# A change to a kernel

A Trainium2 kernel in Tile. Each change is traced through the code before it is run; then its result is given, and at the end why.

## The inputs

From the reference program:

~~~python
D_MODEL = 1024
BATCH = 1
SEQ = 1024
DEPTH = 2
DEC_BATCH = 8
DEC_SEQ = 8
PAST_LEN = 256
PAGE_SIZE = 128
N_A_LAYERS = DEPTH // 2
N_B_LAYERS = DEPTH - N_A_LAYERS
SSM_GROUP = 16
N_GROUPS = D_MODEL // SSM_GROUP
SSM_STATE = 64
SSM_CHUNK = 128
DT_MIN = 1e-3
DT_MAX = 1e-1
N_HEADS = 8
HEAD_DIM = 64
V_DIM = 2 * HEAD_DIM
QK_WIDTH = N_HEADS * 2 * HEAD_DIM
V_WIDTH = N_HEADS * V_DIM
D_FF = 2816
CONV_W = 3
Q_BLOCK = 128
NORM_EPS = 1e-6
kernel_name = 'yoco_s5_diffattn_convffn_step'
~~~

The reference program's inputs, by name, type and shape:

~~~text
x_prompt: float32 [1, 1024, 1024]
x_sample: float32 [8, 8, 1024]
state_ssm_re: float32 [1, 8, 64, 64]
state_ssm_im: float32 [1, 8, 64, 64]
state_conv: float32 [2, 8, 2, 5632]
cache_k: float32 [20, 128, 8, 128]
cache_v: float32 [20, 128, 8, 128]
page_table: int32 [8, 2]
a_pre_g: float32 [1, 1024]
a_post_g: float32 [1, 1024]
ssm_lam_re: float32 [1, 64, 64]
ssm_lam_im: float32 [1, 64, 64]
ssm_log_dt: float32 [1, 64]
ssm_b_re: float32 [1, 64, 64, 16]
ssm_b_im: float32 [1, 64, 64, 16]
ssm_c_re: float32 [1, 64, 16, 64]
ssm_c_im: float32 [1, 64, 16, 64]
ssm_d: float32 [1, 1024]
glu_w: float32 [1, 1024, 2048]
kv_norm_g: float32 [1024]
w_k: float32 [1024, 1024]
w_v: float32 [1024, 1024]
b_pre_g: float32 [1, 1024]
b_post_g: float32 [1, 1024]
w_q: float32 [1, 1024, 1024]
lam_q1: float32 [1, 64]
lam_k1: float32 [1, 64]
lam_q2: float32 [1, 64]
lam_k2: float32 [1, 64]
sub_g: float32 [1, 128]
w_o: float32 [1, 1024, 1024]
f_pre_g: float32 [2, 1024]
f_post_g: float32 [2, 1024]
w_up: float32 [2, 1024, 5632]
conv_w: float32 [2, 3, 5632]
conv_b: float32 [2, 5632]
w_down: float32 [2, 2816, 1024]
~~~

## The kernel

This version passes the check below. Parts that the changes do not touch are left out, as marked.

~~~python
import math
from contextlib import ExitStack
import concourse.bass as bass
import concourse.tile as tile
from concourse import mybir
from concourse.bass import ds, ts
from concourse.masks import make_identity
from concourse._compat import with_exitstack
F32 = mybir.dt.float32
BF16 = mybir.dt.bfloat16
F32R = mybir.dt.float32r
I32 = mybir.dt.int32
AF = mybir.ActivationFunctionType
ALU = mybir.AluOpType
AX = mybir.AxisListType
PSUM = bass.MemoryType.PSUM
DRAM = bass.MemoryType.DRAM
P = 128
D = 1024
KT = D // P
SEQ = 1024
NB = 8
NQ = 8
TS = NB * NQ
T = SEQ + TS
NTT = SEQ // P
G = 64
C = 16
S = 64
L = 8
NCH = SEQ // L
NU = NCH + NB
FF = 2816
F2 = 2 * FF
NF = FF // P
NH = 8
HD = 64
VD = 128
PAST = 256
EPS = 1e-6
LAM_INIT = 0.8 - 0.6 * math.exp(-0.3 * 1)
MAGIC = 12582912.0
RSQ_MAGIC = float(0x5F3759DF - (1 << 22) - (1 << 30))
TWO_PI = 6.283185
HALF_PI = 1.5707963
TG = SEQ + 10 * NB
def bc(ap, axis, n):
    a = ap.unsqueeze(axis)
    shp = list(a.shape)
    shp[axis] = n
    return a.broadcast_to(shp)
def consts():
    import numpy as np
    r = np.arange(P)
    h, j, q = r // 16, (r // 8) % 2, r % 8
    rows = np.stack([8.0 * 2.0 ** -(h + 1.0), q, j == 0, j == 1], axis=1).astype(np.float32)
    sel = ((h * NQ + q)[:, None] == np.arange(NH * NQ)[None, :]).astype(np.float32)
    return {"c_rows": rows, "c_sel": sel}
@with_exitstack
def trunk_kernel(ctx, tc, I, O):
    nc = tc.nc
    V = nc.vector
    A = nc.scalar
    PE = nc.tensor
    GP = nc.gpsimd
    uid = [0]
    def nm(s):
        uid[0] += 1
        return f"{s}_{uid[0]}"
    cpool = ctx.enter_context(tc.tile_pool(name="cpool", bufs=1))
    pspool = ctx.enter_context(tc.tile_pool(name="pspool", bufs=1, space=PSUM))
    dpool = ctx.enter_context(tc.tile_pool(name="dpool", bufs=1, space=DRAM))
    xpool = ctx.enter_context(tc.tile_pool(name="xpool", bufs=1, side="right"))
    def psum(tag="mm"):
        return pspool.tile([P, 512], F32, tag=tag, name=nm(tag), bufs=5 if tag == "mm" else 3)
    def psum_t():
        return psum("tr")
    def ctile(shape, tag, dtype=F32):
        return cpool.tile(shape, dtype, tag=tag, name=tag)
    ident = ctile([P, P], "ident")
    make_identity(nc, ident)
    halfpi = ctile([P, 1], "halfpi")
    V.memset(halfpi, HALF_PI)
    x1d = dpool.tile([T, D], F32, tag="x1d", name="x1d")
    zsd = dpool.tile([24, 96, P], F32, tag="zsd", name="zsd")
    def flat(t, n=512):
        return t[:, 0:n]
    def rstd_from(pool, ss, n, parts, tag, n_mean=D, bufs=None):
        kw = {"bufs": bufs} if bufs else {}
        v = pool.tile([P, n], F32, tag=tag + "v", name=nm("rv"), **kw)
        s = pool.tile([P, n], F32, tag=tag + "s", name=nm("rs"), **kw)
        r = pool.tile([P, n], F32, tag=tag + "r", name=nm("rr"), **kw)
        p = slice(0, parts)
        V.tensor_scalar(v[p], ss, -0.5 / n_mean, -0.5 * EPS, op0=ALU.mult, op1=ALU.add)
        V.tensor_scalar(r[p].bitcast(I32), v[p].bitcast(I32), -0.5, RSQ_MAGIC, op0=ALU.mult, op1=ALU.add)
        for _ in range(3):
            if n == 1:
                V.scalar_tensor_tensor(s[p], r[p], r[p], v[p], op0=ALU.mult, op1=ALU.mult)
            else:
                V.tensor_tensor(s[p], r[p], r[p], ALU.mult)
                V.tensor_tensor(s[p], s[p], v[p], ALU.mult)
            V.scalar_tensor_tensor(r[p], s[p], 1.5, r[p], op0=ALU.add, op1=ALU.mult)
        return r
    xh = xpool.tile([P, KT, T], F32R, tag="xT_hi", name="xT_hi")
    xl = xpool.tile([P, KT, T], F32R, tag="xT_lo", name="xT_lo")
    def split_evac(hi_ap, lo_ap, ps_ap, scale=None):
        if scale is None:
            A.copy(hi_ap, ps_ap)
            V.tensor_tensor(lo_ap, ps_ap, hi_ap.bitcast(F32), ALU.subtract)
        else:
            A.mul(hi_ap, ps_ap, scale)
            V.scalar_tensor_tensor(lo_ap, ps_ap, scale, hi_ap.bitcast(F32), op0=ALU.mult, op1=ALU.subtract)
    def pexp(pool, out, x, shape, tag):
        def pt(shp, t, dtype=F32):
            return pool.tile(shp, dtype, tag=t, name=nm(t))
        xc = pt(shape, tag + "xc")
        n = pt(shape, tag + "n")
        f = pt(shape, tag + "f")
        q = pt(shape, tag + "q")
        p2 = pt(shape, tag + "p2", I32)
        V.tensor_scalar(xc, x, -87.0, 88.0, op0=ALU.max, op1=ALU.min)
        V.tensor_scalar(n, xc, 1.4426950408889634, MAGIC, op0=ALU.mult, op1=ALU.add)
        V.tensor_scalar(n, n, MAGIC, None, op0=ALU.subtract)
        V.scalar_tensor_tensor(f, n, -0.693359375, xc, op0=ALU.mult, op1=ALU.add)
        V.scalar_tensor_tensor(f, n, 2.1219444005469058e-4, f, op0=ALU.mult, op1=ALU.add)
        V.tensor_scalar(q, f, 1.0 / 5040, None, op0=ALU.mult)
        for cf in (1.0 / 720, 1.0 / 120, 1.0 / 24, 1.0 / 6, 0.5, 1.0):
            V.scalar_tensor_tensor(q, q, cf, f, op0=ALU.add, op1=ALU.mult)
        V.tensor_scalar(p2, n, 127.0, 8388608.0, op0=ALU.add, op1=ALU.mult)
        V.scalar_tensor_tensor(out, q, 1.0, p2.bitcast(F32), op0=ALU.add, op1=ALU.mult)
    def s5(then):
        with ExitStack() as c5:
            c5l = ExitStack()
            small = c5.enter_context(tc.tile_pool(name="s5small", bufs=1, side="right"))
            keep = c5l.enter_context(tc.tile_pool(name="s5keep", bufs=1))
            def kt_(shape, tag):
                return (keep if tag in ("Dt", "Yt") else small).tile(shape, F32, tag=tag, name=tag)
            xp = I["x_prompt"][0].rearrange("(k j) d -> k j d", j=L)
            xq = I["x_sample"]
            xsd = dpool.tile([TS, D], F32, tag="xsd", name="xsd")
            def smp(w):
                gw = P // NB * C
                return xsd[:, w * gw : (w + 1) * gw].rearrange("(b j) (g c) -> g b j c", j=L, c=C)
# ... lines 144 to 150 left out
            PH = kt_([P, 4, 8], "PH")
# ... lines 152 to 158 left out
            with tc.tile_pool(name="s5prep", bufs=1, reuse_waits="tile") as pr:
                def pt(shape, tag, dtype=F32):
                    return pr.tile(shape, dtype, tag=tag, name=tag)
# ... lines 162 to 176 left out
                xj = [pr.tile([P, D], F32, tag="xj", name=nm("xj"), bufs=4) for _ in range(4)]
# ... lines 178 to 185 left out
                s1 = pt([TS, 1], "s1")
                A.activation(sq[0:TS], xs, AF.Square, accum_out=s1)
                ss = pt([P, L], "ss")
                for j in range(L):
                    if j >= 4:
                        xj.append(pr.tile([P, D], F32, tag="xj", name=nm("xj"), bufs=4))
                        nc.sync.dma_start(xj[j], xp[:, j])
                    A.activation(sq, xj[j], AF.Square, accum_out=ss[:, j : j + 1])
                for s, h_ in enumerate(("state_ssm_re", "state_ssm_im")):
                    nc.sync.dma_start(ht[:, :, s, :], I[h_][0].rearrange("(q b) g p -> (b g) q p", b=2))
                r = rstd_from(pr, s1, 1, TS, "r1")
                A.mul(xs, xs, r[0:TS])
                nc.sync.dma_start(xsd, xs)
# ... lines 199 to 211 left out
                V.tensor_scalar(th, li, dt_, None, op0=ALU.mult)
                ph = pt([G, S], "ph")
                tn = pt([G, S], "tn")
                V.tensor_scalar(tn, th, 0.15915494309189535, MAGIC, op0=ALU.mult, op1=ALU.add)
                V.tensor_scalar(tn, tn, MAGIC, None, op0=ALU.subtract)
                V.scalar_tensor_tensor(ph, tn, -6.28125, th, op0=ALU.mult, op1=ALU.add)
                V.scalar_tensor_tensor(ph, tn, -1.9353071795864769e-3, ph, op0=ALU.mult, op1=ALU.add)
                V.tensor_scalar(ph, ph, 0.15915494309189535, None, op0=ALU.mult)
                Tm = pt([G, 10, S], "Tm")
                Tn = pt([G, 10, S], "Tn")
                ph8 = pt([G, S], "ph8")
                t8 = pt([G, S], "t8")
                GP.tensor_tensor(Tm[:, 0:9], bc(ph, 1, 9), bc(mv, 2, S), ALU.mult)
                V.tensor_scalar(t8, ph, 8.0, None, op0=ALU.mult)
                V.tensor_scalar(ph8, t8, MAGIC, None, op0=ALU.add)
                V.tensor_scalar(ph8, ph8, MAGIC, None, op0=ALU.subtract)
# ... lines 228 to 243 left out
                R = pt([G, 10, S], "R")
# ... lines 245 to 281 left out
                NT = pt([G, 4, L, 2, S], "NT")
# ... lines 283 to 301 left out
                EX = pt([G, 4, 2, S], "EX")
                for h in range(2):
# ... lines 304 to 306 left out
                    GP.tensor_copy(EX[:, 3, h], ph8[q])
                r = rstd_from(pr, ss, L, P, "r")
                GP.tensor_copy(rs, r)
                btv = bt.rearrange("g s p c -> g (s p) c")
# ... lines 311 to 359 left out
            bp = c5l.enter_context(tc.tile_pool(name="s5blk", bufs=2, reuse_waits="tile"))
            up = c5l.enter_context(tc.tile_pool(name="s5unit", bufs=2, reuse_waits="tile"))
            BG = 8
            NBK = G // BG
            NE = NCH + 1
# ... lines 365 to 367 left out
            def bt_(tag, bufs=None):
                return bp.tile([P, BG, P], F32, tag=tag, name=nm(tag), **({"bufs": bufs} if bufs else {}))
            M1s = [bt_(f"M1{i}", 1) for i in range(2)]
            Rs = [up.tile([P, 3, NE], F32, tag=f"R{i}", name=f"R{i}", bufs=1) for i in range(3)]
# ... lines 372 to 403 left out
            def load(b):
                zk = bp.tile([P, L, P], F32, tag="zk", name=nm("zk"), bufs=3)
                nc.sync.dma_start(zk, xp[:, :, b * P : (b + 1) * P])
                blocks[b] = [zk]
            def scale(b):
                xg = bt_("xg")
                zk = blocks[b][0]
                blocks[b].append(xg)
                for j in range(L):
                    A.mul(v4(xg)[:, :, j], zk[:, j].rearrange("p (g c) -> p g c", c=C), rs[:, j : j + 1])
                    if j % 4 == 3:
                        yield
            def tables(b):
                gs = slice(b * BG, (b + 1) * BG)
                def tb(w):
                    return Dt[:, w, :, gs].rearrange("p j g -> p g j").unsqueeze(3).broadcast_to([P, BG, L, C])
                def yb(w):
                    return Yt[:, w, gs].unsqueeze(2).broadcast_to([P, BG, L, C])
# ... lines 422 to 437 left out
            def lags(b):
# ... lines 439 to 448 left out
                dd = bp.tile([C, BG, C], F32, tag="dd", name=nm("dd"), bufs=1)
# ... lines 450 to 454 left out
            def ut(tag, w=P, bufs=2):
                return up.tile([P, 3, w], F32, tag=tag, name=nm(tag), bufs=bufs)
# ... lines 457 to 476 left out
            def states(k):
                b, u0, nu = units[k]
                U, M2, za = live[k]
                ps, pw = psum(), psum()
                for i in range(nu):
                    PE.matmul(ps[:, i * NU : (i + 1) * NU], M2[:, i, 0:P], U[:, i], start=True, stop=True)
                for i in range(nu):
                    PE.matmul(pw[:, i * P : (i + 1) * P], M2[:, i, 64 : 64 + P], U[:, i, NB:NU], start=True, stop=True)
                live[k] = U, za, ps, pw
            def factors(k):
                g0, nu = units[k][0] * BG + units[k][1], units[k][2]
                A.copy(Rs[k % 3][:, 0:nu, 1:NCH], bc(r8[:, g0 : g0 + nu], 2, NCH - 1))
            def scan(k):
                b, u0, nu = units[k]
                U, za, ps, pw = live[k]
                R = Rs[k % 3]
# ... lines 493 to 503 left out
                E = ut("E", NE)
# ... lines 505 to 510 left out
            def out(k):
                b, u0, nu = units[k]
                zk, xg, gn, cl, cw = blocks[b]
                M1 = M1s[b % 2]
                U, cE, sE = live.pop(k)
                g0 = b * BG + u0
                ps = psum()
                for i in range(nu):
                    o = ps[:, i * P : (i + 1) * P]
                    PE.matmul(o, U[:, i, NB:NU], M1[:, u0 + i], start=True, stop=False)
                    PE.matmul(o, cE[:, i], cl[:, u0 + i], start=False, stop=False)
                    PE.matmul(o, sE[:, i], cw[:, u0 + i], start=False, stop=True)
                pq = ps[:, 3 * P : 4 * P]
                for i in range(nu):
                    PE.matmul(pq[32 * i : 32 * i + 32, 0:P], U[:, i, 0:32], M1[:, u0 + i], start=True, stop=False,
                              skip_group_check=True)
                for i in range(nu):
                    PE.matmul(pq[32 * i : 32 * i + NB, 0:P], G0[:, :, g0 + i], cl[:, u0 + i],
                              start=False, stop=True, skip_group_check=True)
                live[k] = ps
            def gelu(k):
                b, u0, nu = units[k]
                zk, ps = blocks[b][0], live.pop(k)
                A.activation(zk[:, :, u0 * C : (u0 + nu) * C].rearrange("p t (u c) -> p u t c", c=C),
                             ps[:, 0 : nu * P].rearrange("p (u t c) -> p u t c", t=L, c=C),
                             AF.Gelu_apprx_tanh)
                zs = up.tile([P, P], F32, tag="zs", name=nm("zs"))
                A.activation(zs[0 : 32 * nu], ps[0 : 32 * nu, 3 * P : 4 * P], AF.Gelu_apprx_tanh)
                nc.sync.dma_start(zsd[k, 0 : 32 * nu], zs[0 : 32 * nu])
            def z_out(b):
                zk = blocks.pop(b)[0]
                pz = [psum_t(), psum()]
                for jh in range(2):
# ... lines 544 to 557 left out
                def run(*gs):
                    for g in gs:
                        next(g, None)
# ... lines 561 to 644 left out
    wstack = ExitStack()
    pools = {}
    ORDER = [NTT] + list(range(NTT))
    ORDER_U = [0, 3, 1, 4, 2, 5, 6, NTT, 7]
    ORDER_O = [NTT, 0, 3, 1, 4, 2, 5, 6, 7]
    def open_w():
        pools["w"] = wstack.enter_context(tc.tile_pool(name="wpool", bufs=1, reuse_waits="tile"))
    def open_dense():
        if "w" not in pools:
            open_w()
        pools["ph"] = wstack.enter_context(tc.tile_pool(name="phase", bufs=1, reuse_waits="tile"))
    def close_dense():
        wstack.close()
        pools.clear()
    NWX = 11
    def wslot(name, dtype=F32):
        c = pools["wc"] = (pools.get("wc", -1) + 1) % NWX
        return pools["w"].tile([P, 1024], dtype, tag=f"wx{c}", name=nm(name), bufs=1)
    def load_w(parts, gains=None):
        wp = pools["w"]
        raw = wp.tile([P, 1024], F32, tag="raw", name=nm("raw"), bufs=2)
        hi, lo = wslot("whi", F32R), wslot("wlo", F32R)
        for view, src in parts:
            nc.sync.dma_start(view(raw), src)
        if gains is not None:
            n = gains.shape[1]
            rv = raw.rearrange("p (n w) -> p n w", n=n)
            GP.tensor_tensor(rv, rv, bc(gains, 2, 1024 // n), ALU.mult)
        A.copy(hi, raw)
        V.tensor_tensor(lo, raw, hi.bitcast(F32), ALU.subtract)
        return hi, lo
    NACC, NGR = 14, 5
    def slot(tag, shape=None, dtype=F32):
        al = {"gx": "acc", "post": "acc", "junk": "gr"}
        shp, bufs = {"acc": ([P, 2 + SEQ + NB * 10], NACC), "gx": ([P, 4, 2 * P], NACC), "gr": ([P, 512], NGR),
                     "xr": ([P, D], 2), "junk": ([P, D], NGR), "post": ([P, D], NACC),
                     "cvo": ([P, 4, 18], 2), "cpar": ([P, 2 * NF, 20], 1), "ss": ([P, 1], 4)}[tag]
        tag = al.get(tag, tag)
        return pools["ph"].tile(shape or shp, dtype, tag=tag, name=nm(tag), bufs=bufs)
    def mm3(out, lh, ll, rh, rl, start, stop, skip=False):
        kw = {"skip_group_check": True} if skip else {}
        PE.matmul(out, lh, rh, start=start, stop=False, **kw)
        PE.matmul(out, lh, rl, start=False, stop=False, **kw)
        PE.matmul(out, ll, rh, start=False, stop=stop, **kw)
    def tokens(tt):
        return (tt * P, P) if tt < NTT else (SEQ, TS)
    def row_bcast(src):
        t = slot("post")
        nc.sync.dma_start(t, src.partition_broadcast(P))
        return t
    def square_sum(y, n):
        junk = slot("junk", dtype=BF16)
        ss = slot("ss")
        A.activation(junk[0:n], y, AF.Square, accum_out=ss[0:n])
        return ss[0:n]
    def rms_rstd(t, n):
        return rstd_from(pools["ph"], square_sum(t, n), 1, n, "n1", bufs=4)
    def tail_a(y, tt, post, xsrc, xdst, last=False):
        t0, n = tokens(tt)
        xr = slot("xr")
        nc.sync.dma_start(xr[0:n], xsrc(tt))
        halves = (slice(512, D), slice(0, 512)) if last else (slice(0, D),)
        ss = square_sum(y, n)
        for hs in halves:
            V.tensor_tensor(y[:, hs], y[:, hs], post[0:n, hs], ALU.mult)
        r = rstd_from(pools["ph"], ss, 1, n, "n1", bufs=4)
        for hs in halves:
            V.scalar_tensor_tensor(y[:, hs], y[:, hs], r[0:n], xr[0:n, hs], op0=ALU.mult, op1=ALU.add)
            nc.sync.dma_start(xdst(tt)[:, hs], y[:, hs])
    def tail_n(y, tt, gain=None):
        n = tokens(tt)[1]
        r = rms_rstd(y, n)
        if gain is None:
            A.mul(y, y, r[0:n])
        else:
            V.scalar_tensor_tensor(y, y, r[0:n], gain[0:n], op0=ALU.mult, op1=ALU.mult)
    def transposed(y, n):
        ps = psum_t()
        m = y.shape[1] // P
        for c in range(m):
            PE.transpose(ps[:, c * n : (c + 1) * n], y[:, c * P : (c + 1) * P], ident[0:n, 0:n])
        return ps[:, 0 : m * n].rearrange("p (c t) -> p c t", c=m)
    def tail_b(y, tt, scale=None):
        t0, n = tokens(tt)
        for h in range(2):
            split_evac(xh[:, 4 * h : 4 * h + 4, t0 : t0 + n], xl[:, 4 * h : 4 * h + 4, t0 : t0 + n],
                       transposed(y[:, 512 * h : 512 * h + 512], n), scale)
    HT = 384
    class Combos:
        def __init__(self):
            self.tiles = [slot("acc", [P, 3, HT], F32R) for _ in range(8)]
        def view(self, s, part, kt, n=1):
            t, a = divmod(4 * s + kt, 3)
            return self.tiles[4 * part + t][:, a : a + n]
        def rhs(self, s, kt):
            return [self.view(s, part, kt)[:, 0] for part in range(2)]
        def store(self, s, t, c0):
            k = 0
            while k < 4:
                n = min(3 - (4 * s + k) % 3, 4 - k)
                hi, lo = [self.view(s, part, k, n)[:, :, c0 : c0 + P] for part in range(2)]
                split_evac(hi, lo, t[:, k : k + n])
                k += n
        def pair(self, ya, yb, tt):
            t0 = tt * P
# ... lines 750 to 760 left out
    class Tail:
        def __init__(self):
            self.n, self.q, self.combos, self.gain, self.lag = [], [], None, None, 2
        def add(self, y, tt, *a):
            tail_a(y, tt, *a)
            self.norm()
            self.n.append((y, tt))
            if len(self.q) > self.lag:
                self.pop()
        def norm(self):
            for a in self.n:
                tail_n(*a, self.gain)
            self.q += self.n
            self.n = []
        def pop(self):
            if self.q:
                y, tt = self.q.pop(0)
                if self.combos and HT <= tt * P < 2 * HT:
                    self.combos.pair(self.first, y, tt)
                else:
                    tail_b(y, tt)
                    self.first = y
    tail = Tail()
    def x_in(tt):
        t0, n = tokens(tt)
        return I["x_prompt"][0, t0 : t0 + n] if tt < NTT else I["x_sample"].rearrange("b q d -> (b q) d")
    def x_out(tt):
        t0, n = tokens(tt)
        return O["y_prompt"][0, t0 : t0 + n] if tt < NTT else O["y_sample"].rearrange("b q d -> (b q) d")
    def x_scr(buf):
        def f(tt):
            t0, n = tokens(tt)
            return buf[t0 : t0 + n]
        return f
    def sample_pair(t=None):
        t = slot("gx", [P, KT, 2 * TS], F32R) if t is None else t
        A.copy(t[:, :, 0:TS], xh[:, :, SEQ:T].bitcast(F32))
        V.tensor_copy(t[:, :, TS : 2 * TS], xl[:, :, SEQ:T].bitcast(F32))
        return t
    def tok_mm(tt, units, xsx):
        t0, n = tokens(tt)
        ps = psum()
        for kt in range(KT):
            wh, wl = (u[:, kt % 2] for u in units[kt // 2])
            if n == P:
                mm3(ps, xh[:, kt, t0 : t0 + n], xl[:, kt, t0 : t0 + n], wh, wl, kt == 0, kt == KT - 1)
            else:
                PE.matmul(ps, xsx[:, kt], wh, start=kt == 0, stop=False)
                PE.matmul(ps, xsx[:, kt], wl, start=False, stop=kt == KT - 1)
        return ps
    def half_units(wsrc, half, gains=lambda k2: None):
        wv = wsrc.rearrange("(kt p) f -> p kt f", p=P)
        u3 = lambda t: t.rearrange("p (k f) -> p k f", f=512)
        hs = slice(half * 512, half * 512 + 512)
        units = []
        for k2 in range(KT // 2):
            hi, lo = load_w([(u3, wv[:, 2 * k2 : 2 * k2 + 2, hs])], gains(k2))
            units.append((u3(hi), u3(lo)))
        return units
    def fold_sample(dst, ps, t=None):
        t = slot("gr") if t is None else t
        A.copy(t[0:TS], ps[TS : 2 * TS])
        V.tensor_tensor(dst, ps[0:TS], t[0:TS], ALU.add)
    def glu_units(q):
        wv = I["glu_w"][0].rearrange("(kt p) f -> p kt f", p=P)
        u4 = lambda t: t.rearrange("p (k s f) -> p k s f", k=2, s=2)
        u3 = lambda t: t.rearrange("p (k f) -> p k f", k=2)
        us = []
        for k2 in range(KT // 2):
            hi, lo = load_w([(lambda r, s=s: u4(r)[:, :, s],
                              wv[:, 2 * k2 : 2 * k2 + 2, s * D + q * 256 : s * D + (q + 1) * 256])
                             for s in range(2)])
            us.append((u3(hi), u3(lo)))
        return us
    def glu(ws):
        zt = slot("acc")[0:TS, 0:D]
        zv = zt.rearrange("r (b g c) -> r b g c", g=8, c=16)
        for u in range(3):
            for j in range(min(3, 8 - 3 * u)):
                zs = zsd.rearrange("(b u) r w -> u r b w", u=3)[u, 32 * j : 32 * j + NB]
                nc.sync.dma_start(zv[:, :, 3 * u + j], zs.rearrange("s b (t c) -> (s t) b c", c=16))
        post = row_bcast(I["a_post_g"][0])
        tail.gain = row_bcast(I["f_pre_g"][0])
        ao = {}
        for q in range(4):
            if q:
                ws = glu_units(q)
            qs_ = slice(q * 256, (q + 1) * 256)
            for tt in ORDER_U:
                n = tokens(tt)[1]
                if q == 0:
                    ao[tt] = slot("acc")
                    if tt == ORDER_U[4]:
                        tail_b(zt, NTT)
                        xsx = sample_pair()
                ps = tok_mm(tt, ws, None if n == P else xsx)
                if n < P:
                    g = slot("gr")[0:n]
                    fold_sample(g, ps)
                else:
                    g = ps
                sg = slot("gr")
                A.activation(sg[0:n, 0:256], g[:, 256:512], AF.Sigmoid)
                V.tensor_tensor(ao[tt][0:n, qs_], g[:, 0:256], sg[0:n, 0:256], ALU.mult)
                if q == 3:
                    if tt == 0:
                        tail.combos = Combos()
                    y = ao[tt][0:n, 0:D]
                    tail.add(y, tt, post, x_in, x_scr(x1d))
            if q == 0:
                conv_params(0)
                lam_column(cpool)
        tail.norm()
    NPAR = 20
    NCV = 18
    LORD = (NTT, 0, 2, 4, 6)
    def conv_params(i):
        cpar = slot("cpar")
        pools["cpar"] = cpar
        for q in range(6):
            fq = min(8, 2 * NF - 8 * q)
            fs = slice(q * 8 * P, (q * 8 + fq) * P)
            rows = slot("xr")
            nc.sync.dma_start(rows[0:3, 0 : fq * P], I["conv_w"][i, :, fs])
            nc.sync.dma_start(rows[3:4, 0 : fq * P], I["conv_b"][i : i + 1, fs])
            nc.sync.dma_start(rows[4:NPAR, 0 : fq * P],
                                I["state_conv"][i].rearrange("b r f -> (b r) f")[:, fs])
            ps = psum_t()
            for f in range(fq):
                PE.transpose(ps[:, f * NPAR : (f + 1) * NPAR], rows[0:NPAR, f * P : (f + 1) * P],
                             ident[0:NPAR, 0:NPAR])
            V.tensor_copy(cpar[:, q * 8 : q * 8 + fq], ps[:, 0 : fq * NPAR].rearrange("p (f r) -> p f r", r=NPAR))
    def ffn_up(i, down):
        cp = pools["cpar"]
        tail.gain = None
        wv = I["w_up"][i].rearrange("(kt p) f -> p kt f", p=P)
        u3 = lambda t: t.rearrange("p (k f) -> p k f", f=P)
        st, cvos = {}, {}
        cb = tail.combos
        def inputs(f):
            raws, hbs = [], []
            for s in range(2):
                raw = pools["w"].tile([P, 1024], F32, tag="raw", name=nm("raw"), bufs=2)
# ... lines 904 to 918 left out
            for s in range(2):
                hb = slot("acc")
                hs = hb[:, 2 + SEQ :].rearrange("p (b r) -> p b r", r=10)
                GP.memset(hb[:, 0:2], 0.0)
                GP.tensor_copy(hs[:, :, 0:2], cp[:, s * NF + f, 4:NPAR].rearrange("p (b r) -> p b r", r=2))
                hbs.append(hb)
            st[f] = ws, hbs, []
        def prod(ps, w, k0, rhs, start):
            for k in range(4):
                rh, rl = rhs(k)
                mm3(ps[:, 0:HT], w[0][:, k0 + k], w[1][:, k0 + k], rh, rl, start and k == 0, k == 3, True)
        def x(k0, t0):
            return lambda k: (xh[:, k0 + k, t0 : t0 + HT], xl[:, k0 + k, t0 : t0 + HT])
        NAHEAD = 1
        def first(f):
# ... lines 934 to 940 left out
            if f < NAHEAD:
                prod(p1, wg, 4, x(4, 0), False)
                A.copy(hg[:, lo], v1)
                yield
            prod(p2, w12, 4, lambda k: cb.rhs(0, k), True)
            V.tensor_tensor(u2, v2, m1, ALU.add)
            prod(p3, w12, 0, x(0, HT), True)
            prod(p2, w34, 0, lambda k: cb.rhs(1, k), False)
            V.tensor_tensor(u3_, v2, m1, ALU.add)
            V.tensor_tensor(u3_, v3, u3_, ALU.add)
            if f >= NAHEAD:
                prod(p1, wg, 4, x(4, 0), False)
                A.copy(hg[:, lo], v1)
            prod(p3, w34, 4, x(4, HT), False)
            V.tensor_tensor(u2, v3, u2, ALU.add)
            yield
            prod(p2, wv_, 4, lambda k: cb.rhs(2, k), False)
            V.tensor_tensor(m1, v2, m1, ALU.add)
            yield
        def rest(f, s):
            ws, hbs, _ = st[f]
            hi, lo = ws[3 * s]
            hb = hbs[s]
            n0, wd = 2 * HT, T - 2 * HT
            hs = hb[:, 2 + SEQ :].rearrange("p (b r) -> p b r", r=10)
            ps = psum()
            for kt in range(KT):
                mm3(ps[:, 0:wd], hi[:, kt], lo[:, kt], xh[:, kt, n0:T], xl[:, kt, n0:T], kt == 0, kt == KT - 1)
            wp = SEQ - n0
            A.copy(hb[:, 2 + n0 : 2 + SEQ], ps[:, 0:wp])
            A.copy(hs[:, :, 2:10], ps[:, wp:wd].rearrange("p (b q) -> p b q", q=NQ))
        def conv(f, s):
            _, hbs, hcs = st[f]
# ... lines 974 to 977 left out
            hb = hbs[s]
            hs = hb[:, 2 + SEQ :].rearrange("p (b r) -> p b r", r=10)
            hc = slot("acc")[:, 0:TG]
            A.activation(hc, hb[:, 2 : 2 + TG], AF.Identity, bias=cp[:, ft, 3:4], scale=cp[:, ft, 2:3])
# ... lines 982 to 985 left out
            GP.tensor_copy(co[:, 0:2], hb[:, SEQ : SEQ + 2])
            GP.tensor_copy(co[:, 2:NCV].rearrange("p (b r) -> p b r", r=2), hs[:, :, 8:10])
            if s == 0:
                A.activation(hc, hc, AF.Gelu_apprx_tanh)
            hcs.append(hc)
        def outputs(f):
            hcs = st.pop(f)[2]
            V.tensor_tensor(hcs[1], hcs[0], hcs[1], ALU.mult)
            nc.sync.dma_start(gd[f, :, 0:TG], hcs[1])
            if f % 2 == 1:
                cvo = cvos.pop(f - 1)
                ps = psum_t()
                for j in range(4):
# ... lines 999 to 1008 left out
        for _ in range(3):
            next(g)
            tail.pop()
        while tail.q:
            tail.pop()
        for s in range(2):
            rest(0, s)
# ... lines 1016 to 1026 left out
    class Down:
        WOP = ("b11", "t1", "t2", "b21", "b22", "t3", "t4")
        AOP = {"b11": 0, "b21": 1, "t4": 2, "t1": 3, "t2": 4, "t3": 5, "b22": 6}
# ... lines 1030 to 1044 left out
        def weights(self, c):
# ... lines 1046 to 1053 left out
            for e in range(2):
                raw = [pools["w"].tile([P, 1024], F32, tag="raw", name=nm("raw"), bufs=2) for _ in range(2)]
# ... lines 1056 to 1075 left out
        def load(self, c, n=99):
            if c < len(self.plan):
                if c not in self.loads:
                    self.loads[c] = self.weights(c)
                for _ in range(n):
                    if next(self.loads[c], 0) == 0:
                        break
        def piece(self):
            self.np = (self.np + 1) % 10
            return self.pc[self.np] if self.np < 7 else slot("acc", dtype=F32R)[:, 0:896]
        def upto(self, k):
            while self.staged <= min(k, len(self.steps) - 1):
                self.stage(self.staged)
                self.staged += 1
        def stage(self, k):
            c, tt = self.steps[k]
            kind, f0, nf = self.plan[c]
            t0, n = tokens(tt)
            if kind == "p" or tt == NTT:
                w = n if tt < NTT else 10 * NB
# ... lines 1096 to 1133 left out
        def begin(self):
            self.load(0)
            self.upto(1)
    def ffn_down(dn, i, xsrc, xdst, norm):
        acc = {}
        post = [None]
        nch = len(dn.plan)
        def done(tt):
            n = tokens(tt)[1]
            y = acc[tt][0:n, 0:D]
            if n < P:
                u = slot("xr")
                A.copy(u[0:n], acc[tt][n : 2 * n, 0:D])
                V.tensor_tensor(y, y, u[0:n], ALU.add)
            if norm:
                tail.add(y, tt, post[0], xsrc, xdst)
            else:
                tail_a(y, tt, post[0], xsrc, xdst, tt == NTT - 1)
        def plain(k, c, tt):
            kind, f0, nf = dn.plan[c]
            n = tokens(tt)[1]
            if c == 0:
                acc[tt] = slot("acc")
            gx, ws = dn.gx.pop(k), dn.ws[c]
            pa = [psum(), psum()]
            for f in range(nf):
# ... lines 1160 to 1175 left out
        def add(tt, h, ps):
            a = acc[tt][:, h * 512 : (h + 1) * 512]
            V.tensor_tensor(a, ps, a, ALU.add)
        def sample(k, c):
            gx, ws = dn.gx.pop(k), dn.ws[c]
            def prod(ps, o, w, start):
                for e in range(2):
                    for j in range(2):
                        PE.matmul(ps, gx[:, 2 * e + o, 0 : 2 * TS], ws[e, w][j], start=start and e + j == 0,
                                  stop=e + j == 2, skip_group_check=True)
# ... lines 1186 to 1188 left out
            prod(p2, 0, "t1", True)
            prod(p2, 1, "b22", False)
            add(NTT, 1, p2)
            prod(p1, 1, "b21", False)
            add(NTT, 0, p1)
        def pair(k, c, ta):
            gx, ws = dn.gx.pop(k), dn.ws[c]
            def prod(ps, w, start):
                for e in range(2):
                    (ah, al), (wh, wl) = gx[e], ws[e, w]
                    o = dn.AOP[w]
                    mm3(ps, ah[:, o], al[:, o], wh, wl, start and e == 0, e == 1, True)
# ... lines 1201 to 1207 left out
            yield
            prod(p1, "t2", False)
            add(ta, 1, p1)
            yield
# ... lines 1212 to 1214 left out
            yield
            prod(p2, "b22", False)
            add(ta, 1, p2)
            yield
# ... lines 1219 to 1225 left out
        def flush():
            while rest:
                g, cn = rest.pop()
                next(g)
                dn.load(cn, 1)
        def finish():
            while ends:
                done(ends.pop(0))
        for k, (c, tt) in enumerate(dn.steps):
# ... lines 1235 to 1270 left out
    def lam_column(lp):
# ... lines 1272 to 1275 left out
        pr_ = lp.tile([P, 2], F32, tag="lpr", name="lpr")
# ... lines 1277 to 1283 left out
        e = lp.tile([P, 2], F32, tag="le", name="le")
# ... lines 1285 to 1290 left out
    NK = PAST + NQ
    class Samples:
        def __init__(self, pool):
            self.pool = pool
            t = self.t = lambda shape, tag, bufs=1: pool.tile(shape, F32, tag=tag, name=nm(tag), bufs=bufs)
# ... lines 1296 to 1311 left out
            self.pgt = pool.tile([1, NB * 2], I32, tag="pgt", name="pgt", bufs=1)
# ... lines 1313 to 1329 left out
        def new_keys(self):
            ks = slot("acc")[0:TS, 0:D]
            nc.sync.dma_start(ks, kd[SEQ:T])
            self.ksT = slot("cpar", [P, NH, TS])
            ps = psum_t()
            for h in range(NH):
                PE.transpose(ps[:, h * TS : (h + 1) * TS], ks[:, h * P : (h + 1) * P], ident[0:TS, 0:TS])
            V.tensor_copy(self.ksT, ps.rearrange("p (h t) -> p h t", t=TS))
        def page(self, cache, b, n):
            t = slot("acc")
            pg = nc.sync.value_load(self.pgt[0:1, 2 * b + n : 2 * b + n + 1], min_val=0,
                                    max_val=I["cache_k"].shape[0] - 1)
            nc.sync.dma_start(t[:, 0:D], I[cache][ds(pg, 1)].rearrange("o p h e -> (o p) (h e)"))
            return t
# ... lines 1344 to 1357 left out
        def scores(self, b):
            kT = self.kT.pop(b)
            ps = psum()
            for hp in range(2):
# ... lines 1362 to 1367 left out
            V.tensor_scalar(mx, mx, -1.0, None, op0=ALU.mult)
            A.activation(st, st, AF.Exp, bias=mx, accum_out=sl)
            V.reciprocal(sl, sl)
            V.tensor_tensor(sl, sl, self.rc, ALU.mult)
# ... lines 1372 to 1374 left out
        def weights(self, b):
            st, cb = self.st.pop(b)
            ps = psum_t()
            for n in range(3):
                w = min(P, NK - n * P)
                PE.matmul(ps[0:w, n * TS : (n + 1) * TS], st[:, n * P : n * P + w], cb, start=True, stop=True)
            if b % 4 == 0:
                self.wt = slot("xr", [P, 4, 3, TS])
            wt = self.wt[:, b % 4]
            A.copy(wt[:, 0:2], ps[:, 0 : 2 * TS].rearrange("p (n t) -> p n t", t=TS))
            A.copy(wt[0:NQ, 2], ps[0:NQ, 2 * TS : 3 * TS])
            self.w[b] = wt
        def values(self, b):
            wt = self.w.pop(b)
            vp = [self.page("cache_v", b, n) for n in range(2)] + [slot("acc")]
            nc.sync.dma_start(vp[2][0:NQ, 0:D], vd[SEQ + b * NQ : SEQ + (b + 1) * NQ])
# ... lines 1391 to 1399 left out
            ob, sq = self.obs[b % 4], self.sq
            ss = self.t([P, 2], "oss", 2)
            pv = ps[:, 0 : 2 * VD].rearrange("p (g e) -> p g e", e=VD)
            A.copy(ob, pv)
            for g in range(2):
                A.activation(sq, ob[:, g], AF.Square, accum_out=ss[:, g : g + 1])
            r = rstd_from(self.pool, ss, 2, P, "nos", n_mean=VD, bufs=2)
            V.tensor_tensor(ob, ob, bc(r, 2, VD), ALU.mult)
            dst = od[SEQ + b * NQ : SEQ + (b + 1) * NQ].rearrange("q (g c e) -> q g c e", g=2, c=4)
            for c in range(4):
                nc.sync.dma_start(dst[:, :, c], ob[40 * c : 40 * c + NQ])
    def kv_proj(sa):
# ... lines 1412 to 1421 left out
        def q_steps():
            for half in range(2):
                ps = psum()
                for k2 in range(KT // 2):
                    raw = pools["w"].tile([P, 1024], F32, tag="raw", name=nm("raw"), bufs=2)
# ... lines 1427 to 1430 left out
                    for i in range(2):
                        kt = 2 * k2 + i
                        PE.matmul(ps, xsq[:, kt], u3(hi)[:, i], start=kt == 0, stop=False, skip_group_check=True)
                        PE.matmul(ps, xsq[:, kt], u3(lo)[:, i], start=False, stop=kt == KT - 1, skip_group_check=True)
                fold_sample(qtok[half], ps)
            sa.queries(qtok)
        qs = q_steps()
        for wname, oname, scr in (("w_k", "k", kd), ("w_v", "v", vd)):
            op = O[oname + "_prompt"][0].rearrange("t h e -> t (h e)")
            os_ = O[oname + "_sample"].rearrange("b q h e -> (b q) (h e)")
            for half in range(2):
                ws = half_units(I[wname], half, kvg)
                hs = slice(half * 512, half * 512 + 512)
                for tt in ORDER:
                    t0, n = tokens(tt)
                    ps = tok_mm(tt, ws, xsx)
                    o = slot("gr")
                    if n == P:
                        A.copy(o, ps)
                    else:
                        fold_sample(o[0:n], ps)
                    nc.sync.dma_start(scr[t0 : t0 + n, hs], o[0:n])
                    nc.sync.dma_start(op[t0 : t0 + n, hs] if tt < NTT else os_[:, hs], o[0:n])
                    tail.pop()
                    if oname == "k" and (9 * half + ORDER.index(tt)) % 2 == 1:
                        next(qs, None)
# ... lines 1457 to 1474 left out
    def attention():
        with ExitStack() as ca:
            ap1 = ca.enter_context(tc.tile_pool(name="att1", bufs=1, reuse_waits="tile"))
            ap = ca.enter_context(tc.tile_pool(name="att", bufs=1, reuse_waits="tile"))
            def at(shape, tag, bufs=1, dtype=F32, pool=None):
                return (pool or ap).tile(shape, dtype, tag=tag, name=nm(tag), bufs=bufs)
            wq = I["w_q"][0].rearrange("(kt p) f -> p kt f", p=P)
            heads = {}
            QY = (1, 3, 5)
            def bias(h):
                tb = at([P, SEQ], "tb", 2, pool=ap1)
                if h == 0:
                    GP.iota(tb, pattern=[[4, SEQ]], base=-4 * (SEQ - P), channel_multiplier=-4,
                            allow_small_or_imprecise_dtypes=True)
                    GP.affine_select(tb[:, SEQ - P :], tb[:, SEQ - P :], pattern=[[-1, P]], compare_op=ALU.is_ge,
                                     fill=-1e32, base=0, channel_multiplier=1)
                else:
                    GP.tensor_scalar(tb, heads[h - 1]["tb"], 0.5, None, op0=ALU.mult)
                return tb
            def values_in(h):
                v = heads[h]["v"] = at([P, NTT, VD], f"v{h % 2}")
                (nc.sync if h else GP).dma_start(v, vd[0:SEQ, h * P : (h + 1) * P].rearrange("(n p) e -> p n e", p=P))
            def prep(h):
                hc = slice(h * P, (h + 1) * P)
                H = heads[h] = {}
# ... lines 1500 to 1543 left out
            def row_in(tt):
                t0, n = tokens(tt)
                e = D if tt == NTT else D - 2 * P
                rows[tt] = at([P, D], ("kr", "row")[tt % 2])
                nc.sync.dma_start(rows[tt][0:n, 0:e], od[t0 : t0 + n, 0:e])
            def row_T(tt):
                t = rows.pop(tt)
                if tt < NTT:
                    for h in (NH - 2, NH - 1):
                        A.copy(t[:, h * P : (h + 1) * P], heads[h]["oh"][:, tt])
                tail_b(t[0 : tokens(tt)[1]], tt, sgc)
            us = []
            def o_weights(k2):
                wv = I["w_o"][0].rearrange("(kt p) f -> p kt f", p=P)
                tags = (("qwh", "qwl"), ("kh00", "kh10"), ("kl00", "kl10"), ("qx00", "qx10"))[k2]
                raw = at([P, 2, 512], "qraw")
                hi, lo = [at([P, 2, 512], t, 1, F32R) for t in tags]
                nc.sync.dma_start(raw, wv[:, 2 * k2 : 2 * k2 + 2, 0:512])
                A.copy(hi, raw)
                (GP if k2 < OWG else V).tensor_tensor(lo, raw, hi.bitcast(F32), ALU.subtract)
                us.append((hi, lo))
            def o_half(tt, us, xsx):
                t0, n = tokens(tt)
                ps = tok_mm(tt, us, xsx)
                o = at([P, 512], "oo", 2)
                if n == P:
                    A.copy(o, ps)
                else:
                    fold_sample(o[0:n], ps, at([P, 512], "oo", 2))
                (GP if tt in OL else nc.scalar).dma_start(yod[t0 : t0 + n], o[0:n])
            def stage_a(h, i):
                H = heads[h]
# ... lines 1576 to 1578 left out
                S_ = [at([P, SEQ], f"S{j}", 4) for j in range(2)]
                for j in range(2):
                    for c in range(nch):
# ... lines 1582 to 1584 left out
                        qt = H["qx"][j][:, i * P : (i + 1) * P]
                        PE.matmul(ps[:, 0:w], qt, H["kh"][j][:, k0 : k0 + w], start=True, stop=False)
                        PE.matmul(ps[:, 0:w], qt, H["kl"][j][:, k0 : k0 + w], start=False, stop=True)
                        b0 = (NTT - 1 - i) * P + k0
                        V.tensor_tensor_reduce(S_[j][:, k0 : k0 + w], ps[:, 0:w], H["tb"][:, b0 : b0 + w],
                                               0.125, -3e38, ALU.add, ALU.max, mx[:, j, c : c + 1])
                V.tensor_reduce(sm, mx[:, :, 0:nch], AX.X, ALU.max, negate=True)
                for j in range(2):
                    A.activation(S_[j][:, 0:nk], S_[j][:, 0:nk], AF.Exp, bias=sm[:, j : j + 1],
                                 accum_out=sl[:, j : j + 1])
                return S_, sl
            def stage_b(h, i, S_, sl, mid=None):
                H = heads[h]
# ... lines 1598 to 1604 left out
                for kb0 in range(0, i + 1, 4):
# ... lines 1606 to 1610 left out
                    A.copy(wt[:, 0:nb], ps[:, 0 : nb * P].rearrange("p (b q) -> p b q", q=P))
                    if mid is not None and kb0 == 0:
                        mid()
                    for b in range(nb):
# ... lines 1615 to 1618 left out
                oj = at([P, VD], "oj", 2, BF16)
                A.activation(oj, oh, AF.Square, accum_out=H["ss"][:, i : i + 1])
                if h == NH - 1:
                    r = rstd_from(ap, H["ss"][:, i : i + 1], 1, P, "n1", n_mean=VD, bufs=2)
                    V.tensor_scalar(oh, oh, r, None, op0=ALU.mult)
                elif i == QORD[-1]:
                    r = rstd_from(ap, H["ss"], NTT, P, "no", n_mean=VD)
                    V.tensor_tensor(H["oh"], H["oh"], bc(r, 2, VD), ALU.mult)
                    if h < NH - 2:
# ... lines 1628 to 1631 left out
            LA = 3
            OL = (0,)
            OWG = 4
            OWN = (-3, -2, -1, 0)
            STEPS = [0, 1, 1, 2, 2, 3, 3, 4, 4, 4]
            steps = {}
            QORD = [0, 1, 2, 3, 4, 5, 6, 7]
            items = [(h, QORD[i] if h < NH - 1 else NTT - 1 - i) for h in range(NH) for i in range(NTT)]
            live = {}
            for n in range(-LA, len(items)):
# ... lines 1642 to 1656 left out
                if n % NTT == 0:
                    heads[h]["ss"] = at([P, NTT], "sso", 2)
                    heads[h]["oh"] = at([P, NTT, VD], "oh", 2)
                if n == (NH - 1) * NTT:
                    row_in(NTT)
                    row_in(NTT - 1)
                if h < NH - 1:
                    stage_b(h, i, *live.pop(n))
                elif i == NTT - 1:
                    row_T(NTT)
                    row_in(i - 1)
                    stage_b(h, i, *live.pop(n))
                else:
                    def mid():
                        if i == NTT - 2:
                            o_half(NTT, us, sample_pair(at([P, KT, 2 * TS], "v0", 1, F32R)))
                        else:
                            o_half(i + 2, us, None)
                    stage_b(h, i, *live.pop(n), mid)
                    row_T(i + 1)
                    if i:
                        row_in(i - 1)
            o_half(1, us, None)
            row_T(0)
            o_half(0, us, None)
    def o_proj():
        ws = half_units(I["w_o"][0], 1)
        post = row_bcast(I["b_post_g"][0])
        tail.gain, tail.lag = row_bcast(I["f_pre_g"][1]), 1
        conv_params(1)
        xsx = sample_pair()
        for tt in ORDER_O:
            if tt == 0:
                tail.combos = Combos()
            t0, n = tokens(tt)
            y = slot("acc")
            nc.sync.dma_start(y[0:n, 0:512], yod[t0 : t0 + n])
            ps = tok_mm(tt, ws, xsx)
            if n == P:
                A.copy(y[:, 512:D], ps)
            else:
                fold_sample(y[0:n, 512:D], ps)
            tail.add(y[0:n, 0:D], tt, post, x_scr(x2d), x_scr(x3d))
        tail.norm()
    dtile = lambda name, shape: dpool.tile(shape, F32, tag=name, name=name)
    x2d = dtile("x2d", [T, D])
    gd = dtile("gd", [NF, P, TG])
    x3d = dtile("x3d", [T, D])
    kd = dtile("kd", [T, D])
    vd = dtile("vd", [T, D])
    od = dtile("od", [T, D])
    yod = dtile("yod", [T, 512])
    kvgc = ctile([P, KT], "kvg")
    bpgc = ctile([P, KT], "bpg")
    nlam = ctile([P, 1], "nlam")
    sgc = ctile([P, 1], "sgc")
    first = {}
    def glu_first():
        open_w()
        first["ws"] = glu_units(0)
    s5(glu_first)
    open_dense()
    glu(first["ws"])
    down = Down(0)
    ffn_up(0, down)
    ffn_down(down, 0, x_scr(x1d), x_scr(x2d), True)
    with tc.tile_pool(name="satt", bufs=1, reuse_waits="tile") as sp:
        kv_proj(Samples(sp))
    close_dense()
    attention()
    open_dense()
    o_proj()
    down = Down(1)
    ffn_up(1, down)
    ffn_down(down, 1, x_scr(x3d), x_out, False)
    close_dense()
_INS = ["x_prompt", "x_sample", "state_ssm_re", "state_ssm_im", "state_conv", "cache_k", "cache_v", "page_table",
# ... lines 1734 to 1736 left out
_OUTS = [("y_prompt", (1, SEQ, D)), ("y_sample", (NB, NQ, D)), ("ssm_re_prompt", (1, 1, G, S)),
# ... lines 1738 to 1740 left out
def kernel(**inputs):
    import numpy as np
    import concourse.bacc as bacc
    from concourse.bass_utils import run_bass_kernel_spmd
    nc = bacc.Bacc("TRN2", target_bir_lowering=False, num_devices=1)
    arrays, I, O = {}, {}, {}
    for name, a in [(n, inputs[n]) for n in _INS] + list(consts().items()):
        a = np.ascontiguousarray(a)
        arrays[f"in_{name}_dram"] = a
        I[name] = nc.dram_tensor(f"in_{name}_dram", a.shape, mybir.dt.from_np(a.dtype), kind="ExternalInput").ap()
    for name, shape in _OUTS:
        O[name] = nc.dram_tensor(f"out_{name}_dram", shape, F32, kind="ExternalOutput").ap()
# ... lines 1753 to 1757 left out
~~~

## The check

Each version is built for the chip and then run in the instruction-level simulator with its race detector on. The run must end, and the outputs must be finite and agree with the reference within bounds. A version can fail by a data race, a semaphore race, a deadlock, NaN or inf, wrong values, a read of memory that it has not written, or a refusal by the build. The simulator fills memory that was never written with NaN and refuses most reads of bytes that still belong to an earlier tile. Tile gives a tile its slot at its first write; tiles of one tag take their slots in the order in which the code first writes them, while other ready work may be reordered; a deadlock over slots is found when the kernel is built. The race detector takes semaphore waits and drains, with what follows from them, as order. Queue order serves between TensorE's matmuls and transposes, except in the row-tile case below; on another engine it does not order a compute instruction's write after an earlier compute instruction's read, whatever the distance. It also counts as data races, when nothing orders them, two engines on one PSUM bank and 32-partition quadrant, reads included; two matmuls from different row tiles of one tiling mode into one bank and quadrant; and two Pool instructions in which different Q7 cores both read or both write the same 16 partitions, the cores being counted from each operand's start partition. A wait on an engine's compute instruction covers its earlier compute instructions. Most reads of SBUF or PSUM bytes last written under another tensor's name are refused, padding included.

## Change 1, to the kernel above

~~~diff
--- before.py
+++ after.py
@@ -85,15 +85,22 @@
     zsd = dpool.tile([24, 96, P], F32, tag="zsd", name="zsd")
     def flat(t, n=512):
         return t[:, 0:n]
-    def rstd_from(pool, ss, n, parts, tag, n_mean=D, bufs=None):
+    def rstd_from(pool, ss, n, parts, tag, n_mean=D, bufs=None, pre=None, aside=False):
         kw = {"bufs": bufs} if bufs else {}
         v = pool.tile([P, n], F32, tag=tag + "v", name=nm("rv"), **kw)
         s = pool.tile([P, n], F32, tag=tag + "s", name=nm("rs"), **kw)
         r = pool.tile([P, n], F32, tag=tag + "r", name=nm("rr"), **kw)
         p = slice(0, parts)
-        V.tensor_scalar(v[p], ss, -0.5 / n_mean, -0.5 * EPS, op0=ALU.mult, op1=ALU.add)
+        if pre is None:
+            V.tensor_scalar(v[p], ss, -0.5 / n_mean, -0.5 * EPS, op0=ALU.mult, op1=ALU.add)
+        else:
+            V.scalar_tensor_tensor(v[p], ss, -0.5 / n_mean, pre, op0=ALU.mult, op1=ALU.add)
         V.tensor_scalar(r[p].bitcast(I32), v[p].bitcast(I32), -0.5, RSQ_MAGIC, op0=ALU.mult, op1=ALU.add)
         for _ in range(3):
+            if aside:
+                GP.tensor_scalar(s[p], r[p], r[p], v[p], op0=ALU.mult, op1=ALU.mult)
+                GP.tensor_scalar(r[p], s[p], 1.5, r[p], op0=ALU.add, op1=ALU.mult)
+                continue
             if n == 1:
                 V.scalar_tensor_tensor(s[p], r[p], r[p], v[p], op0=ALU.mult, op1=ALU.mult)
             else:
@@ -695,25 +702,41 @@
     def square_sum(y, n):
         junk = slot("junk", dtype=BF16)
         ss = slot("ss")
-        A.activation(junk[0:n], y, AF.Square, accum_out=ss[0:n])
+        A.activation(junk[0:n, 0 : y.shape[1]], y, AF.Square, accum_out=ss[0:n])
         return ss[0:n]
-    def rms_rstd(t, n):
-        return rstd_from(pools["ph"], square_sum(t, n), 1, n, "n1", bufs=4)
+    def aside(tt):
+        return tt < 6
+    sums = {}
+    def part(y, tt, post, c0, c1):
+        n = tokens(tt)[1]
+        ss = square_sum(y[:, c0:c1], n)
+        p = pools["ph"].tile([P, 1], F32, tag=f"pre{tt}", name=nm("pre"), bufs=1)[0:n]
+        if c0:
+            GP.tensor_scalar(ss, ss, -0.5 / D, None, op0=ALU.mult)
+            GP.tensor_tensor(p, ss, sums[tt][0], ALU.add)
+        else:
+            GP.tensor_scalar(p, ss, -0.5 / D, -0.5 * EPS, op0=ALU.mult, op1=ALU.add)
+        V.tensor_tensor(y[:, c0:c1], y[:, c0:c1], post[0:n, c0:c1], ALU.mult)
+        sums[tt] = p, c1
     def tail_a(y, tt, post, xsrc, xdst, last=False):
         t0, n = tokens(tt)
         xr = slot("xr")
         nc.sync.dma_start(xr[0:n], xsrc(tt))
         halves = (slice(512, D), slice(0, 512)) if last else (slice(0, D),)
-        ss = square_sum(y, n)
-        for hs in halves:
-            V.tensor_tensor(y[:, hs], y[:, hs], post[0:n, hs], ALU.mult)
-        r = rstd_from(pools["ph"], ss, 1, n, "n1", bufs=4)
+        pre, c = sums.pop(tt, (None, 0))
+        ss = square_sum(y[:, c:], n)
+        if c:
+            V.tensor_tensor(y[:, c:], y[:, c:], post[0:n, c:], ALU.mult)
+        else:
+            for hs in halves:
+                V.tensor_tensor(y[:, hs], y[:, hs], post[0:n, hs], ALU.mult)
+        r = rstd_from(pools["ph"], ss, 1, n, "n1", bufs=4, pre=pre, aside=aside(tt))
         for hs in halves:
             V.scalar_tensor_tensor(y[:, hs], y[:, hs], r[0:n], xr[0:n, hs], op0=ALU.mult, op1=ALU.add)
             nc.sync.dma_start(xdst(tt)[:, hs], y[:, hs])
     def tail_n(y, tt, gain=None):
         n = tokens(tt)[1]
-        r = rms_rstd(y, n)
+        r = rstd_from(pools["ph"], square_sum(y, n), 1, n, "n1", bufs=4, aside=aside(tt))
         if gain is None:
             A.mul(y, y, r[0:n])
         else:
@@ -862,7 +885,9 @@
                 sg = slot("gr")
                 A.activation(sg[0:n, 0:256], g[:, 256:512], AF.Sigmoid)
                 V.tensor_tensor(ao[tt][0:n, qs_], g[:, 0:256], sg[0:n, 0:256], ALU.mult)
-                if q == 3:
+                if q < 3:
+                    part(ao[tt][0:n, 0:D], tt, post, 256 * q, 256 * q + 256)
+                else:
                     if tt == 0:
                         tail.combos = Combos()
                     y = ao[tt][0:n, 0:D]
@@ -1691,6 +1716,7 @@
             t0, n = tokens(tt)
             y = slot("acc")
             nc.sync.dma_start(y[0:n, 0:512], yod[t0 : t0 + n])
+            part(y[0:n, 0:D], tt, post, 0, 512)
             ps = tok_mm(tt, ws, xsx)
             if n == P:
                 A.copy(y[:, 512:D], ps)
~~~

### Trace

1. The hunks in order.
 - `rstd_from` gains `pre` (a [n,1] operand added in v) and `aside`, which sends the three Newton rounds to GpSimd as `GP.tensor_scalar` with pointer scalars. Tags n1v, n1s and n1r are as before.
 - `square_sum` narrows the junk write to `y.shape[1]` columns. `rms_rstd` goes. `aside(tt)`, the dict `sums` and `part` are new. `part` uses tags gr (for junk), ss and `pre{tt}` (pool "phase", [P,1] F32, `bufs=1`).
 - `tail_a` pops `sums`, squares only `y[:, c:]`, and passes `pre` and `aside`.
 - `tail_n` calls `rstd_from` directly with `aside`.
 - `glu` calls `part` for q = 0, 1, 2 on columns 256q to 256q+256.
 - `o_proj` calls `part` once per tt on columns 0 to 512, after the DMA from `yod`.

2. Are the names and call signatures sound? Inside `rstd_from`, `aside` is the boolean parameter. In `tail_a` and `tail_n`, `aside(tt)` resolves to the function in the enclosing scope, and neither assigns that name. `part` appears in `Combos` only as a method argument and as a comprehension variable, so both uses are local. `s5` and attention callers of `rstd_from` leave `pre=None, aside=False` and keep the old instructions.

3. Operand legality of the new GpSimd rounds. `GP.tensor_scalar(s[p], r[p], r[p], v[p], op0=ALU.mult, op1=ALU.mult)` has SBUF operands only, [n,1] each, F32, and both pointer scalars share a dtype. The result is r·r·v. The next line gives (s+1.5)·r, the same as the `V.scalar_tensor_tensor` forms. The core-ownership question is whether different Q7 cores both read or both write the same 16 partitions; all operands start at partition 0, so each core stays in its own 16 partitions. `s` and `r` are written there before they are read, `r` by the Vector bit trick and `v` by the line above. PSUM is not touched.

4. Arithmetic of the split sum. For q=0, p = -0.5/D·ss0 - 0.5·EPS. For q=1 and q=2, ss is scaled by -0.5/D and added to the earlier p. In `tail_a`, c = 768, ss covers columns 768 to 1024, and v = -0.5/D·ss + pre. The total is -0.5/D·Σ - 0.5·EPS, equal to the old v. The square in `part` precedes `V.tensor_tensor(y[:, c0:c1], ..., post...)` on the same columns, and Tile tracks that write after read. In `tail_a` only columns 768 onward are multiplied by post, so each column gets it once. The values would agree.

5. Widths. `junk[0:n, 0 : y.shape[1]]` gets 256 columns in `part`, 512 in `o_proj`, and 1024 from `tail_n`; the tile is [P, D]. The accumulator output is [n,1]. For tt = NTT, n = 64, and p is sliced `[0:n]`. The shapes match.

6. Now the slots of `pre{tt}`, with tt = 0 as the case. `pools["ph"].tile([P, 1], F32, tag=f"pre{tt}", ..., bufs=1)` is called on every call of `part`, not once per tt.
 - Trip q=0: tile A is created. `c0` is 0, so `GP.tensor_scalar(p, ss, ...)` writes A, which takes the only slot of tag pre0. `sums[0] = (A, 256)`.
 - Trip q=1: tile B is created with the same tag. `c0` is 256, so the else branch is not taken. `GP.tensor_scalar(ss, ss, -0.5 / D, None, ...)` touches only ss. Then comes `GP.tensor_tensor(p, ss, sums[tt][0], ALU.add)`: the output is B (its first write) and the second input is A.

7. Can B get the slot? One slot exists for the tag. A slot returns to the pool when the old tile's release has run, and that release depends on every accessor of A. The accessors of A are the q=0 write and this q=1 add. B needs a slot at its first write, and that first write is the same q=1 add. So the add needs A released, and A's release needs the add done. The cycle has one instruction and its own release in it.

8. Does anything break this cycle? Reordering of other ready work cannot, as no other instruction releases A. A different tt has its own tag, so no other slot helps. `reuse_waits="tile"` on the phase pool names how waits are placed; no printed line says that it lets a tile take a slot whose occupant is still to be read. `sums[tt] = p, c1` replaces the Python reference only after the add is traced, and the add already holds A as an input. A contrast is in `bias(h)`: it reads `heads[h - 1]["tb"]` while writing a new tb, and there the tag has 2 slots, so the old and the new tile live together. Here the number is 1.

9. Which tt meets it? `ORDER_U = [0, 3, 1, ...]`; the first add traced is tt = 0 at q=1. All nine tt repeat it at q=1, and again at q=2 (tile C reading B). `if q < 3` is unconditional for them, so the path is always taken.

10. Does an earlier refusal come during tracing, before the slots are scheduled? The new instructions of steps 3 to 5 are legal. Space grows by nine tags of [P,1], 32 bytes per partition each after padding, 288 bytes in all; the total of the phase pool cannot be formed, since parts of the users are left out. That leaves a small residual for a space refusal.

11. Other slots of the new traffic. Tag ss has 4 buffers. Each ss in `part` is written by ScalarE, read and scaled by GpSimd, and then is finished, so it rotates. In `tail_a` ss ends at the v line. Tag gr is shared by junk, g and sg with 5 buffers. Within one iteration junk's only access is the Square, so its slot is free again once the Square has run.

12. `o_proj`: `part(y[0:n, 0:D], tt, post, 0, 512)` runs once per tt with c0 = 0, writing a fresh `pre{tt}` in the reopened phase pool. `tail.add` pops it and reads it in v. No tile of the tag reads another, so this use closes. Its y columns 0 to 512 come from the `yod` DMA and 512 onward from the copy or fold, each before its reader. `ffn_down` is partly left out; `tail_a` there pops `(None, 0)` and takes the whole width.

13. Weighing: races, NaN and wrong values found no line to stand on. The self-dependence at `GP.tensor_tensor(p, ss, sums[tt][0], ALU.add)` with `bufs=1` holds on every schedule, and slot allocation meets it at the first q=1 trip in `glu`. The forecast is that the build finds a deadlock over the slot of tag pre0 (or whichever `pre{tt}` add it reaches first), and nothing is simulated.

Verdict before the run: it deadlocks (chance of passing: 4 in 100).

### Result

The version deadlocked.

~~~text
DeadlockException: Deadlock detected!
Tile pre_517_2917 (needed by I-2919, InstTensorTensor from kernel.py::716) is waiting for a slot of tag 'pre0' of pool 'phase' (bufs=1); all of that tag's slots are held by pre_424_2439.
Tile xr_662_3709 (needed by I-3710, InstDMACopy from kernel.py::724) is waiting for a slot of tag 'xr' of pool 'phase' (bufs=2); all of that tag's slots are held by xr_641_3600, xr_649_3647.
Tile pre_522_2952 (needed by I-2954, InstTensorTensor from kernel.py::716) is waiting for a slot of tag 'pre3' of pool 'phase' (bufs=1); all of that tag's slots are held by pre_430_2474.
Tile pre_527_2987 (needed by I-2989, InstTensorTensor from kernel.py::716) is waiting for a slot of tag 'pre1' of pool 'phase' (bufs=1); all of that tag's slots are held by pre_436_2509.
Tile pre_532_3022 (needed by I-3024, InstTensorTensor from kernel.py::716) is waiting for a slot of tag 'pre4' of pool 'phase' (bufs=1); all of that tag's slots are held by pre_442_2544.
Tile ss_536_3055 (needed by I-3056, InstActivation from kernel.py::705) is waiting for a slot of tag 'ss' of pool 'phase' (bufs=4); all of that tag's slots are held by ss_516_2915, ss_521_2950, ss_526_2985, ss_531_3020.
Tile mm_577_3260 (needed by I-3261, InstMatmult from kernel.py::693) is waiting for a slot of tag 'mm' of pool 'pspool' (bufs=5); all of that tag's slots are held by mm_538_3061, mm_543_3096, mm_548_3131, mm_555_3162, mm_572_3225.
Tile raw_628_3557 (needed by I-3560, InstDMACopy from kernel.py::675) is waiting for a slot of tag 'raw' of pool 'wpool' (bufs=2); all of that tag's slots are held by raw_622_3543, raw_625_3550.
Tile wlo_624_3545 (needed by I-3549, InstTensorTensor from kernel.py::681) is waiting for a slot of tag 'wx7' of pool 'wpool' (bufs=1); all of that tag's slots are held by whi_561_3198.
Tile whi_626_3551 (needed by I-3555, InstTensorCopy from kernel.py::680) is waiting for a slot of tag 'wx8' of pool 'wpool' (bufs=1); all of that tag's slots are held by wlo_562_3199.
[cut]
~~~

## Trying a fix

Steps 6 and 7 found it: `pre_517_2917`, needed by I-2919, waits on `pre_424_2439` for `pre0`'s only slot; `pre3`, `pre1` and `pre4` repeat this. The message is cut. The running sum needs one tile per `tt`, updated in place, which costs no space.

~~~diff
--- before.py
+++ after.py
@@ -711,9 +711,10 @@
         n = tokens(tt)[1]
         ss = square_sum(y[:, c0:c1], n)
-        p = pools["ph"].tile([P, 1], F32, tag=f"pre{tt}", name=nm("pre"), bufs=1)[0:n]
         if c0:
+            p = sums[tt][0]
             GP.tensor_scalar(ss, ss, -0.5 / D, None, op0=ALU.mult)
-            GP.tensor_tensor(p, ss, sums[tt][0], ALU.add)
+            GP.tensor_tensor(p, ss, p, ALU.add)
         else:
+            p = pools["ph"].tile([P, 1], F32, tag=f"pre{tt}", name=nm("pre"), bufs=1)[0:n]
             GP.tensor_scalar(p, ss, -0.5 / D, -0.5 * EPS, op0=ALU.mult, op1=ALU.add)
         V.tensor_tensor(y[:, c0:c1], y[:, c0:c1], post[0:n, c0:c1], ALU.mult)
~~~

Each `pre{tt}` tile is now created once per `tt` in `glu` and once in `o_proj`, so no add waits for its own release; the `ss`, `mm` and weight waits in the message likely followed from it. The nine tags keep their 288 bytes. What remains is a second fault hidden so far: the space of the left-out users, the GpSimd Newton rounds, or another slot cycle. None shows in the printed lines, so a pass is likely. Chance of passing: 83 in 100.

The patched version passed the check.

The run confirms that one tile per `tt`, updated in place, removes the slot wait, and that the space, Newton-round and slot risks of the forecast did not come about under the check; the patched version was not run on a chip. The patch cures the fault for the check and keeps the split sum and the GpSimd rounds. It gives up nothing of the change. A tag with `bufs=2` would be another place to mend, at 288 bytes more; that was not run.

## Why change 1 failed

The rule that decides the case is Tile's: a tile gets its slot at its first write, as the check states, and the slot is free again only after the last accessor of the tile that holds it, as step 7 says. Before the change, `square_sum` took the whole row in one call and no sum was carried from one tile of a tag into the next.

On a chip. The build stops while the instructions are being ordered, so no program exists and nothing reaches a chip.

The trace in hindsight. The forecast was right; steps 6 and 7 decided it. Step 11 is false on one point: it says that each `ss` of `part` is finished after the scaling and rotates. For q=1 the add still reads `ss`, and since that add is stuck the slot is never freed; the message shows all four `ss` slots held. This follows from the cycle of step 7 and does not change the forecast. Recounted: nine tags at 32 bytes are 288 bytes, `c` is 768 after three parts in `glu`, and `tb` has 2 slots in `bias`. Step 8's doubt about `reuse_waits="tile"` is settled by the message: it does not free a slot still to be read. Step 10's space doubt is settled by the patched version, which keeps the same tags. The patched version also bears out the operands, sums and widths of steps 3 to 5, in the simulator. The sum of the phase pool and `ffn_down` rested on left-out lines, as steps 10 and 12 said.

To carry over. When a change carries a running value across calls in a tile made anew each time under one tag, check whether the instruction that first writes the new tile, or one that needs that write, still reads the old one; with `bufs=1` the first write then waits for a release that waits for it.
